# A change to a kernel

A Trainium2 kernel in raw Bass. Each change is traced through the code before it is run; then its result is given, and at the end why.

## The inputs

From the reference program:

~~~python
D_MODEL = 1024
BATCH = 1
SEQ = 1024
DEPTH = 1
PLE_DIM = 256
EPS = 1e-6
HG_HEADS = 4
HG_DK = 128
HG_DV = 128
HG_WIDTH = HG_HEADS * HG_DK
HG_CHUNK = 64
RET_HEADS = 4
RET_DK = 128
RET_DV = 256
RET_QK_WIDTH = RET_HEADS * RET_DK
RET_V_WIDTH = RET_HEADS * RET_DV
RET_CHUNK = 128
ROPE_BASE = 10000.0
IN_SPLITS = [HG_WIDTH, HG_WIDTH, HG_WIDTH, HG_WIDTH,
             RET_QK_WIDTH, RET_QK_WIDTH, RET_V_WIDTH, RET_V_WIDTH,
             D_MODEL, D_MODEL]
IN_TOTAL = sum(IN_SPLITS)
N_GROUPS = 4
EXPERTS_PER_GROUP = 8
N_EXPERTS = N_GROUPS * EXPERTS_PER_GROUP
TOP_K_IN_GROUP = 2
D_EXPERT = 256
kernel_name = 'hybrid_hgrn2_retention_hmoe_block'
_drawn_inputs = setup_inputs
def setup_inputs(seed: int = 0) -> dict:
    key = jax.random.key(seed)
    ks = jax.random.split(key, 24)
    f32 = jnp.float32
    def nrm(k, shape, fan):
        return jax.random.normal(k, shape, f32) * (fan ** -0.5)
    def gain(k, shape):
        return 1.0 + 0.02 * jax.random.normal(k, shape, f32)
    return {
        'x': jax.random.normal(ks[0], (BATCH, SEQ, D_MODEL), f32),
        'p': jax.random.normal(ks[1], (DEPTH, BATCH, SEQ, PLE_DIM), f32),
        'mix_norm': gain(ks[2], (DEPTH, D_MODEL)),
        'w_in': nrm(ks[3], (DEPTH, D_MODEL, IN_TOTAL), D_MODEL),
        'hg_lb_logits': 0.5 * jax.random.normal(ks[4], (DEPTH + 1, HG_WIDTH), f32),
        'hg_norm': gain(ks[5], (DEPTH, HG_DV)),
        'ret_norm': gain(ks[6], (DEPTH, RET_DV)),
        'w_branch_a': nrm(ks[7], (DEPTH, HG_WIDTH, D_MODEL), HG_WIDTH),
        'w_branch_b': nrm(ks[8], (DEPTH, RET_V_WIDTH, D_MODEL), RET_V_WIDTH),
        'w_out': nrm(ks[9], (DEPTH, D_MODEL, D_MODEL), D_MODEL),
        'ffn_norm': gain(ks[10], (DEPTH, D_MODEL)),
        'w_router_group': nrm(ks[11], (DEPTH, D_MODEL, N_GROUPS), D_MODEL),
        'b_router_group': 0.01 * jax.random.normal(ks[12], (DEPTH, N_GROUPS), f32),
        'w_router_expert': nrm(ks[13], (DEPTH, D_MODEL, N_EXPERTS), D_MODEL),
        'b_router_expert': 0.01 * jax.random.normal(ks[14], (DEPTH, N_EXPERTS), f32),
        'w_expert_gate': nrm(ks[15], (DEPTH, N_EXPERTS, D_MODEL, D_EXPERT), D_MODEL),
        'w_expert_up': nrm(ks[16], (DEPTH, N_EXPERTS, D_MODEL, D_EXPERT), D_MODEL),
        'w_expert_down': nrm(ks[17], (DEPTH, N_EXPERTS, D_EXPERT, D_MODEL), D_EXPERT),
        'ple_norm': gain(ks[18], (DEPTH, D_MODEL)),
        'w_ple_gate': nrm(ks[19], (DEPTH, D_MODEL, D_MODEL), D_MODEL),
        'w_ple_proj': nrm(ks[20], (DEPTH, PLE_DIM, D_MODEL), PLE_DIM),
        'final_norm': gain(ks[21], (D_MODEL,)),
    }
def setup_inputs(seed=0):
    import zlib
    import numpy as np
    out = dict(_drawn_inputs(seed))
    spreads = {}
    factors = {'hg_norm': 10.97,
     'ret_norm': 11.892,
     'b_router_group': 6.343,
     'b_router_expert': 14.468,
     'ple_norm': 64.0,
     'final_norm': 7.563,
     'ffn_norm': 3.167}
    for name, (base, spread) in spreads.items():
        noise = np.random.default_rng([zlib.crc32(name.encode()), seed]).standard_normal(out[name].shape)
        drawn = base * np.exp(spread * noise) if base else spread * noise
        out[name] = __import__('jax').numpy.asarray(drawn.astype(out[name].dtype))
    for name, factor in factors.items():
        out[name] = (out[name] * factor).astype(out[name].dtype)
    return out
~~~

## The kernel

This version passes the check below. Parts that the changes do not touch are left out, as marked.

~~~python
from contextlib import ExitStack
import numpy as np
import concourse.bass as bass
import concourse.mybir as mybir
F32 = mybir.dt.float32
F32R = mybir.dt.float32r
I32 = mybir.dt.int32
ALU = mybir.AluOpType
ACT = mybir.ActivationFunctionType
AX = mybir.AxisListType
P = 128
S = 1024
D = 1024
KT = D // P
TT = S // P
HALF = 512
EPS = 1e-6
HG_HEADS, HG_DK, HG_DV = 4, 128, 128
HG_CHUNK = 64
HG_NC = S // HG_CHUNK
RET_HEADS, RET_DK, RET_DV = 4, 128, 256
HG_W = HG_HEADS * HG_DV
# ... lines 23 to 28 stand in the diff
RV = RK + RET_QK
RGATE = RV + RET_V
GA = RGATE + RET_V
GB = GA + D
# ... lines 33 to 36 left out
DE = 256
# ... lines 38 to 44 left out
CHUNKS = 3 * EXPERTS
FINALS = 6
RAW_AT = (64, 192, 88, 96, 120, 128, 136, 72, 80, 144, 184)
HI_AT = (46, 54, 104, 112)
# ... lines 49 to 54 stand in the diff
    def add(self, ins):
        ins.then_inc(self.sem, 1)
        self.n += 1
        return self.n
    def wait(self, n=None):
        self.eng.wait_ge(self.sem, self.base + (self.n if n is None else n))
# ... lines 61 to 63 left out
def over(eng, n, body):
    body(0)
    if n > 2:
        with eng.Fori(1, n - 1) as i:
            body(i)
    if n > 1:
        body(n - 1)
def at(i, n):
    return isinstance(i, int) and i == n
def first(i):
    return at(i, 0)
def bc(ap, dim, n):
    a = ap.unsqueeze(dim)
    shape = list(a.shape)
    shape[dim] = n
# ... lines 79 to 87 left out
        self.nc, self.stage, self.ctx = nc, stage, ExitStack()
# ... lines 89 to 92 left out
    def sb(self, name, shape, dt=F32):
        return self.ctx.enter_context(self.nc.sbuf_tensor(f"{self.stage}_{name}", shape, dt))
    def ps(self, name, shape):
        return self.ctx.enter_context(self.nc.psum_tensor(f"{self.stage}_{name}", shape, F32))
    def sem(self, name):
        self.sems.append(self.nc.alloc_semaphore(f"{self.stage}_{name}"))
        return self.sems[-1]
    def block(self):
        return self.ctx.enter_context(self.nc.Block())
def three_passes(nc, out, parts):
    n = len(parts)
    for k, (sh, sl, mh, ml) in enumerate(parts):
        nc.tensor.matmul(out, sh, mh, start=(k == 0), stop=False)
        nc.tensor.matmul(out, sh, ml, start=False, stop=False)
        mm = nc.tensor.matmul(out, sl, mh, start=False, stop=(k == n - 1))
    return mm
class Ring:
    def __init__(self, nc, m, kt, w, used, per=1, name="w", slots=None, asked=None, split=None):
        self.nc = nc
        self.raw, self.hi, self.lo = slots or Ring.slots(m, kt, w, name)
        self.asked = asked is not None
        self.loaded = asked or [m.sem(f"{name}_loaded{u}") for u in range(2)]
        self.hi_ok, self.lo_ok = split or (m.sem(name + "_hi_ok"), m.sem(name + "_lo_ok"))
        self.used, self.per = used, per
    @staticmethod
    def slots(m, kt, w, name, raw=None):
        return (raw or m.sb(name + "_raw", [P, 2, kt, w]), m.sb(name + "_hi", [P, 2, kt, w], F32R),
                m.sb(name + "_lo", [P, 2, kt, w], F32R))
    def ask(self, sp, blocks, sources, loaded):
        sp.wait_ge(self.lo_ok, blocks)
        for u in range(2):
            sp.dma_start(self.raw[:, u], sources[u]).then_inc(loaded[u], 16)
    def load(self, sp, i, u, src, kt=KT):
        if first(i) and self.asked:
            return
        if not first(i):
            sp.wait_ge(self.lo_ok, 2 * i - 1 + u)
        sp.dma_start(self.raw[:, u, 0:kt], src).then_inc(self.loaded[u], 16)
    def split_hi(self, act, i, u, kt=KT):
        act.wait_ge(self.loaded[u], 16 * i + 16)
        if not first(i):
            act.wait_ge(self.used, self.per * (2 * i - 1 + u))
        self.nc.scalar.copy(self.hi[:, u, 0:kt], self.raw[:, u, 0:kt]).then_inc(self.hi_ok, 1)
    def split_lo(self, dve, i, u, kt=KT):
        dve.wait_ge(self.hi_ok, 2 * i + u + 1)
        self.nc.vector.tensor_tensor(self.lo[:, u, 0:kt], self.raw[:, u, 0:kt],
                                     self.hi[:, u, 0:kt].bitcast(F32), ALU.subtract).then_inc(self.lo_ok, 1)
def normalised_values(nc, dram, kept):
    W, BLOCKS, QUARTERS = 512, (HI, RV, RV + 512), 4
    KQ = KT // QUARTERS
    with Memory(nc, "vals") as m:
        values, hT_hi, hT_lo, ident = kept["values"], kept["hT_hi"], kept["hT_lo"], kept["ident"]
# ... lines 145 to 151 left out
        turned = kept["sums"][:].rearrange("p u a b -> p u (a b)").rearrange("p u (k c) -> p u k c", c=P)
        sums = m.ps("sums", [P, 4, W])
        x_in = [m.sem(f"x_in{t}") for t in range(TT)]
        w_in = [m.sem(f"w_in{n}") for n in range(QUARTERS)]
        consts = m.sem("consts")
        summed, mean_ok, rooted, rstd_ok = m.sem("summed"), m.sem("mean_ok"), m.sem("rooted"), m.sem("rstd_ok")
        scaled, turned_ok, hT_hi_ok, hT_lo_ok = m.sem("scaled"), m.sem("turned_ok"), m.sem("hT_hi_ok"), m.sem("hT_lo_ok")
# ... lines 159 to 203 left out
            def square(t):
                act.wait_ge(x_in[t], 16)
                if t:
                    act.wait_ge(summed, t)
                nc.scalar.activation(ring_raw[:, 0].rearrange("p k c -> p (k c)"), x(t), ACT.Square,
                                     accum_out=stat[:, 0, t:t + 1]).then_inc(summed, 1)
# ... lines 210 to 304 left out
        def _(pe):
            def turn(t):
                for half in range(2):
                    pe.wait_ge(scaled, 2 * t + half + 1)
                    if t >= 2:
                        pe.wait_ge(hT_lo_ok, 2 * (t - 2) + half + 1)
                    for k in range(4 * half, 4 * half + 4):
                        mm = nc.tensor.transpose(turned[:, t % 2, k, :], x(t)[:, k * P:(k + 1) * P], ident[:])
                    mm.then_inc(turned_ok, 1)
# ... lines 314 to 330 left out
            for t in range(TT):
                products(0, t)
                if t + 2 < TT:
                    turn(t + 2)
            for b in (1, 2):
                for t in range(TT):
# ... lines 337 to 343 stand in the diff
    for half in halves:
        cols = slice(half * HALF, (half + 1) * HALF)
        mm = three_passes(nc, sums[:, half, :],
# ... lines 347 to 350 left out
def hgrn_heads(nc, dram, kept):
# ... lines 352 to 354 left out
    with Memory(nc, "hgrn") as m:
# ... lines 356 to 366 left out
        sums = kept["sums"]
        pairs = m.ps("pairs", [P, 2, TT, HG_CHUNK])
        turned = [m.ps("turned0", [P, 4, P]), m.ps("turned1", [P, 4, P])]
        consts, bound_d, bound, zeroed = m.sem("consts"), m.sem("bound_d"), m.sem("bound"), m.sem("zeroed")
        projected, sig, f_ok, k_ok = m.sem("projected"), m.sem("sig"), m.sem("f_ok"), m.sem("k_ok")
# ... lines 372 to 375 left out
        out_ok, out_stored = m.sem("out_ok"), m.sem("out_stored")
        ring = Ring(nc, m, KT, P, projected, slots=kept["weight_slots"], asked=kept["asked"]["hgrn"],
                    split=kept["hgrn_split"])
        values, ident = kept["values"], kept["ident"]
        w_in = dram["w_in"].rearrange("(k p) c -> p k c", p=P)
# ... lines 381 to 645 left out
                output(i, 1)
# ... lines 647 to 652 stand in the diff
        q_in = m.sb("q_in", [P, S])
# ... lines 654 to 661 left out
        sums = kept["sums"]
# ... lines 663 to 667 left out
        projected, copied, swap_ok = m.sem("projected"), m.sem("copied"), m.sem("swap_ok")
        parts, rot_ok, q_in_ok = m.sem("parts"), m.sem("rot_ok"), m.sem("q_in_ok")
        k_turned, k_tok_ok = m.sem("k_turned"), m.sem("k_tok_ok")
# ... lines 671 to 676 stand in the diff
        w_in = dram["w_in"].rearrange("(k p) c -> p k c", p=P)
# ... lines 678 to 689 stand in the diff
                sp.wait_ge(copied, 2 * i + 2)
                if i:
                    sp.wait_ge(rot_ok, 2 * i)
                sp.dma_start(swapped[0:H], raw[H:P]).then_inc(swap_ok, 16)
# ... lines 694 to 700 stand in the diff
                if i:
                    act.wait_ge(rot_ok, 2 * i)
                    act.wait_ge(swap_ok, 32 * i)
                    act.wait_ge(projected, 2 * i + u - 1)
                nc.scalar.copy(raw[:, u, :], sums[:, u].rearrange("p a b -> p (a b)")).then_inc(copied, 1)
# ... lines 706 to 708 left out
            def head(i):
                def keys(half):
# ... lines 711 to 723 stand in the diff
                                   outs[:]).then_inc(out_stored, 1)
            for i in range(RET_HEADS):
                head(i)
        @block.vector
        def _(dve):
# ... lines 729 to 742 left out
            def head(i):
                def score(half):
                    dve.wait_ge(paired, 2 * i + half + 1)
                    nc.vector.tensor_tensor(scores[:, 4 * half:4 * half + 4, :], pairs[:],
                                            intra[:, i:i + 1, :].to_broadcast([P, 4, P]), ALU.mult).then_inc(scored, 1)
                def states(g):
                    dve.wait_ge(kv_ok, 4 * i + g + 1)
                    for c in range(2 * g, min(2 * g + 2, SU)):
                        if c:
                            dve.wait_ge(state_ok, SU * i + c)
# ... lines 753 to 785 stand in the diff
            def chunk(t, c):
# ... lines 787 to 789 left out
            def head(i):
# ... lines 791 to 797 left out
                def pair(half):
                    if half or i:
                        pe.wait_ge(scored, 2 * i + half)
                    for j in range(4):
                        c = 4 * half + j
                        mm = nc.tensor.matmul(pairs[:, j, :], chunk(rot[:, 1, :], c), chunk(rot[:, 0, :], c),
                                              start=True, stop=True)
                    mm.then_inc(paired, 1)
# ... lines 806 to 849 left out
            for i in range(RET_HEADS):
# ... lines 851 to 990 stand in the diff
    def at(self, name, kib, shape, dt=F32):
        return self.nc.alloc_sbuf_tensor_at(f"two_{name}", shape, dt, offset=self.start + int(kib * 1024))
    def pair(self, name, kib, shape):
        return self.at(name + "_raw", kib, shape), self.at(name + "_lo", kib, shape, F32R)
class ExpertRing:
    def __init__(self, nc, m, board):
        self.nc = nc
        self.slots = [board.pair(f"chunk{n}", kib, [P, CHUNK]) for n, kib in enumerate(RAW_AT)]
        self.his = [board.at(f"hi{n}", kib, [P, CHUNK], F32R) for n, kib in enumerate(HI_AT)]
        self.landed = [m.sem(f"landed{n}") for n in range(SLOTS)]
        self.hi_ok, self.lo_ok, self.used = m.sem("ring_hi_ok"), m.sem("ring_lo_ok"), m.sem("ring_used")
# ... lines 1002 to 1021 left out
    def load(self, sp, dram, n):
        if n >= SLOTS:
            sp.wait_ge(self.used, n - SLOTS + 1)
        c = self.chunk_at(n)
        sp.dma_start(self.raw(n)[:], dram["w_e"][c * P:(c + 1) * P, :]).then_inc(self.landed[n % SLOTS], 16)
    def wait_landed(self, eng, n):
        eng.wait_ge(self.landed[n % SLOTS], 16 * (n // SLOTS) + 16)
    def split_hi(self, act, n):
        self.wait_landed(act, n)
        if n >= HI_SLOTS:
            act.wait_ge(self.used, n - HI_SLOTS + 1)
        self.nc.scalar.copy(self.high(n)[:], self.raw(n)[:]).then_inc(self.hi_ok, 1)
    def split_lo(self, dve, n):
        dve.wait_ge(self.hi_ok, n + 1)
        self.nc.vector.tensor_tensor(self.low(n)[:], self.raw(n)[:], self.high(n)[:].bitcast(F32),
                                     ALU.subtract).then_inc(self.lo_ok, 1)
def second_part(nc, dram, kept, out):
    KA, KB = HG_W // P, RET_V // P
    R = GROUPS + EXPERTS
    T, G, E, N = TT, GROUPS, EXPERTS, PER_GROUP
    KD = DE // P
    KP = PLE // P
    last = KT - 1
    with Memory(nc, "two") as m:
        board = Board(nc, kept["start"])
        ident = kept["ident"]
        m.sb("room", [P, int(ROOM * 256)])
        banks = m.ps("banks", [P, 8, HALF])
        def banks_at(first_bank, n):
# ... lines 1051 to 1059 stand in the diff
        kts = [KT, KT, KA, KB]
        m_hi, (m_raw, m_lo) = board.at("m_hi", 0, [P, KT, S], F32R), board.pair("m", 32, [P, KT, S])
# ... lines 1062 to 1074 left out
        sq = board.at("sq", 136, [P, D])
# ... lines 1076 to 1109 left out
        turned_ok, copied = ([m.sem(f"{n}{part}") for part in range(2)] for n in ("turned_ok", "copied"))
        routed = m.sem("routed")
        summed, mean_ok, rooted, rstd_ok = m.sem("summed"), m.sem("mean_ok"), m.sem("rooted"), m.sem("rstd_ok")
# ... lines 1113 to 1121 left out
        silu = board.at("silu", 40, [P, 2, DE])
        hT_hi, hT_lo = board.at("hT2_hi", 42, [P, 2, KD, P], F32R), board.at("hT2_lo", 44, [P, 2, KD, P], F32R)
# ... lines 1124 to 1128 left out
        silu_ok, h_ok, h_turned = m.sem("silu_ok"), m.sem("h_ok"), m.sem("h_turned")
        hT_hi_ok, hT_lo_ok, y_ok = m.sem("hT_hi_ok"), m.sem("hT_lo_ok"), m.sem("y_ok")
# ... lines 1131 to 1151 left out
        gate = board.at("gate", 0, [P, D])
# ... lines 1153 to 1163 left out
        LAST_PARTS = [(slice(0, HALF), 2, 6, 0), (slice(HALF, HALF + 256), 3, 7, 0), (slice(HALF + 256, D), 4, 7, 256)]
# ... lines 1165 to 1168 left out
        def slot(c, n):
            return 2 * c + n // 2, n % 2
# ... lines 1171 to 1178 left out
        def further(eng, n, before, body, after=None):
# ... lines 1180 to 1188 left out
        def _(dve):
            V = nc.vector
            def gated_by(c, n, half=None):
                part = sig[:, n] if half is None else sig[:, n, half * HALF:(half + 1) * HALF]
                sums = banks_at(4 + 2 * n, 2) if half is None else banks[:, 4 + 2 * n + half, :]
                dve.wait_ge(multiplied, products(c, 2 + n, 1 if half is None else half))
                dve.wait_ge(sig_ok, 2 * c + n + 1)
                V.tensor_tensor(part, sums, part, ALU.mult).then_inc(gated, 1)
            def wo_split(n, ks, count):
                dve.wait_ge(wo_hi_ok, count)
                V.tensor_tensor(wo_lo[n][:, ks, :], wo_raw[n][:, ks, :], wo_hi[n][:, ks, :].bitcast(F32),
                                ALU.subtract).then_inc(wo_lo_ok, 1)
# ... lines 1201 to 1209 stand in the diff
                gated_by(c, 1)
                dve.wait_ge(gated, 2 * c + 2)
                V.tensor_tensor(sig[:, 0], sig[:, 0], sig[:, 1], ALU.add).then_inc(merged_ok, 1)
# ... lines 1213 to 1589 left out
        def _(sp):
            def load(c, n):
                i, u = slot(c, n)
                src = [w_in[:, :, bass.ds(GA + c * P, P)], w_in[:, :, bass.ds(GB + c * P, P)],
                       w_a[:, :, bass.ds(c * P, P)], w_b[:, :, bass.ds(c * P, P)]][n]
                ring.load(sp, i, u, src, kts[n])
            w_out = dram["w_out"].rearrange("(k p) c -> p k c", p=P)
# ... lines 1597 to 1607 stand in the diff
                    sp.wait_ge(merged_ok, c + 1)
                    sp.dma_start(dram["merged"][bass.ds(c * P, P), :], sig[:, 0]).then_inc(merged_out, 16)
            over(sp, KT, tile)
            sp.wait_ge(merged_out, 16 * last)
            sp.wait_ge(multiplied, products(last, 1, 1))
            for k in range(last):
                sp.dma_start(m_raw[:, k], dram["merged"][k * P:(k + 1) * P, :]).then_inc(m_in[k], 16)
            sp.wait_ge(multiplied, products(last, 3, 1))
            for t in range(TT):
                sp.dma_start(x2[:, t, :], dram["x"][t * P:(t + 1) * P, :]).then_inc(x_in[t], 16)
            for n in (1, 2):
                c, width = wo_cols[n]
# ... lines 1620 to 1650 left out
            def spill(j):
                sp.wait_ge(chunks.used, CHUNKS + j)
                e = sp.value_load(owner_i[0:1, bass.ds(j, 1)], min_val=0, max_val=EXPERTS - 1)
                src = dram["w_e"][0:CHUNKS * P, :].rearrange("(e c p) n -> e p c n", p=P, c=3)[bass.ds(e, 1)].rearrange(
# ... lines 1655 to 1677 left out
            sp.wait_ge(last_stored, 16)
# ... lines 1679 to 1685 stand in the diff
                    if n:
                        act.wait_ge(merged_ok, c)
                    else:
# ... lines 1689 to 1698 stand in the diff
            def wo_split(n, ks):
                A.copy(wo_hi[n][:, ks, :], wo_raw[n][:, ks, :]).then_inc(wo_hi_ok, 1)
            act.wait_ge(ring.lo_ok, 4 * KT)
            act.wait_ge(wo_in[0], 16)
            wo_split(0, slice(0, KT))
            def m_split(k):
                act.wait_ge(m_in[k], 16)
                A.copy(m_hi[:, k], m_raw[:, k]).then_inc(m_hi_ok, 1)
# ... lines 1707 to 1720 left out
            def square(t, half):
                act.wait_ge(evicted, 8 + t + 1 if half else 4 + t // 2 + 1)
                if t or half:
                    act.wait_ge(summed, 2 * t + half)
                cols = slice(half * HALF, (half + 1) * HALF)
                A.activation(sq[:, cols], x2[:, t, cols], ACT.Square, scale=D ** -0.5,
                             accum_out=stat[:, half, t:t + 1]).then_inc(summed, 1)
            def copy(t, part):
                act.wait_ge(turned_ok[part], t + 1)
                if t >= 2:
                    act.wait_ge(routed, t - 1)
                A.copy(whole[:, t % 2, 4 * part:4 * part + 4, :], banks[:, part, :].rearrange("p (k t) -> p k t", t=P)
                       ).then_inc(copied[part], 1)
# ... lines 1734 to 1873 left out
                def square(n):
                    cols = LAST_PARTS[n][0]
                    act.wait_ge(summed4, 2 * t + n)
                    act.wait_ge(mixed, 4 * t + 2 * n + 2)
                    A.activation(sq3[:, cols], x2[:, t, cols], ACT.Square, scale=D ** -0.5,
                                 accum_out=stat[:, (4, 5, 0)[n], t:t + 1]).then_inc(summed4, 1)
# ... lines 1880 to 1956 left out
                nc.gpsimd.memset(stat[:, 0, :], 0.0).then_inc(results_ok, 1)
# ... lines 1958 to 1967 stand in the diff
                        three_passes(nc, banks[:, 2 * n + half, :], [
                            (ring.hi[:, u, k, :], ring.lo[:, u, k, :], kept["hT_hi"][:, k, cols], kept["hT_lo"][:, k, cols])
                            for k in range(KT)]).then_inc(multiplied, 1)
# ... lines 1971 to 1983 left out
            def project(n, t, sums, waits=False, between=None):
                for k in range(KT):
# ... lines 1986 to 1991 left out
                    hi, lo = (a[:, k, t * P:(t + 1) * P] for a in (m_hi, m_lo))
# ... lines 1993 to 2256 left out
    scale = RET_DK ** -0.5
# ... lines 2258 to 2270 left out
def build(nc, dram, out):
    dram = dict(dram)
# ... lines 2273 to 2276 left out
    with Memory(nc, "kept") as top:
        kept = {"ident": top.sb("ident", [P, P])}
        with Memory(nc, "mix") as mix:
            kept["start"] = nc.sbuf_base
            kept["hT_hi"] = mix.sb("hT_hi", [P, KT, S], F32R)
            kept["hT_lo"] = mix.sb("hT_lo", [P, KT, S], F32R)
# ... lines 2283 to 2301 stand in the diff
           ffn_norm, w_router_group, b_router_group, w_router_expert, b_router_expert,
           w_expert_gate, w_expert_up, w_expert_down, ple_norm, w_ple_gate, w_ple_proj, final_norm):
    def turned(v):
# ... lines 2305 to 2329 left out
    dram = {n: nc.dram_tensor(n, a.shape, mybir.dt.from_np(a.dtype), kind="ExternalInput").ap()
            for n, a in arrays.items()}
# ... lines 2332 to 2335 left out
~~~

## The check

Each version is built for the chip and then run in the instruction-level simulator with its race detector on. The run must end, and the outputs must be finite and agree with the reference within bounds. A version can fail by a data race, a semaphore race, a deadlock, NaN or inf, wrong values, a read of memory that it has not written, or a refusal by the build. The simulator fills memory that was never written with NaN and refuses most reads of bytes that still belong to an earlier tile.

## Change 1, to the kernel above

~~~diff
--- before.py
+++ after.py
@@ -23,6 +23,7 @@
 RET_QK = RET_HEADS * RET_DK
 RET_V = RET_HEADS * RET_DV
 VW = HG_W + RET_V
+HEADS = HG_HEADS + RET_HEADS
 HQ, HF, HI, HGATE = 0, HG_W, 2 * HG_W, 3 * HG_W
 RQ = 4 * HG_W
 RK = RQ + RET_QK
@@ -49,6 +50,7 @@
 SLOTS, HI_SLOTS = len(RAW_AT), len(HI_AT)
 LEAD = 2
 ROOM_AT, ROOM = 184, 23.3125
+RSTD_AT = 206
 class Steps:
     def __init__(self, eng, sem, base=0):
         self.eng, self.sem, self.base, self.n = eng, sem, base, 0
@@ -337,7 +339,7 @@
                     products(b, t)
 def first_weights(dram, stage):
     w_in = dram["w_in"].rearrange("(k p) c -> p k c", p=P)
-    cols = {"hgrn": (HF, HQ), "reten": (RQ + P, RK + P), "gate": (HGATE, HGATE + P), "merge": (GA, GB)}[stage]
+    cols = {"hgrn": (HF, HQ), "reten": (RQ + P, RK + P), "gate": (HGATE + 2 * P, HGATE + 3 * P)}[stage]
     return [w_in[:, :, c:c + P] for c in cols]
 def project_block(nc, pe, ring, kept, i, u, sums, per_done, halves=(0, 1)):
     pe.wait_ge(ring.lo_ok, 2 * i + u + 1)
@@ -647,6 +649,9 @@
 def retention_heads(nc, dram, kept):
     NC = TT
     with Memory(nc, "reten") as m:
+        SUMS = TT // RET_HEADS
+        sq = m.sb("sq", [P, 2, HALF])
+        mean, root, rstd = m.sb("mean", [P, TT, HEADS - 1]), m.sb("root", [P, TT, HEADS - 1]), kept["rstd"]
         raw = m.sb("raw", [P, 2, S])
         swapped = m.sb("swapped", [P, 2, S])
         rot = m.sb("rot", [P, 2, S])
@@ -671,6 +676,8 @@
         paired, scored = m.sem("paired"), m.sem("scored")
         kv_ok, state_ok = m.sem("kv_ok"), m.sem("state_ok")
         out_ok, out_stored = m.sem("out_ok"), m.sem("out_stored")
+        squared, reduced = m.sem("squared"), m.sem("reduced")
+        means, rooted, rstd_ok = m.sem("means"), m.sem("rooted"), kept["rstd_ok"]
         ring = Ring(nc, m, KT, P, projected, slots=kept["weight_slots"], asked=kept["asked"]["reten"],
                     split=kept["reten_split"])
         values, ident = kept["values"], kept["ident"]
@@ -678,12 +685,24 @@
         SU = NC - 1
         H = P // 2
         block = m.block()
+        def parts_of(i):
+            parts = [(values[:, t, 0:HG_W], mean[:, t, 0:HG_HEADS], HG_DV) for t in range(SUMS * i, SUMS * i + SUMS)]
+            if i:
+                col = HG_W + (i - 1) * RET_DV
+                parts += [(values[:, 2 * g:2 * g + 2, col:col + RET_DV], mean[:, 2 * g:2 * g + 2, HG_HEADS + i - 1], RET_DV)
+                          for g in range(4)]
+            return parts
+        def parts_before(i):
+            return sum(len(parts_of(n)) for n in range(i))
         @block.sync
         def _(sp):
             for tile, name in ((cos, "cos"), (sin, "sin"), (intra, "ret_intra"), (inter, "ret_inter"),
                                (to_state, "ret_to_state"), (decay, "ret_decay")):
                 sp.dma_start(tile[:], dram[name]).then_inc(consts, 16)
             def head(i):
+                if i + 2 == RET_HEADS:
+                    ring.load(sp, i + 1, 0, w_in[:, :, HGATE:HGATE + P])
+                    ring.load(sp, i + 1, 1, w_in[:, :, HGATE + P:HGATE + 2 * P])
                 if i + 2 < RET_HEADS:
                     ring.load(sp, i + 1, 0, w_in[:, :, RQ + (i + 2) * RET_DK:RQ + (i + 3) * RET_DK])
                     ring.load(sp, i + 1, 1, w_in[:, :, RK + (i + 2) * RET_DK:RK + (i + 3) * RET_DK])
@@ -694,7 +713,7 @@
                 sp.dma_start(swapped[H:P], raw[0:H]).then_inc(swap_ok, 16)
             for i in range(RET_HEADS):
                 head(i)
-            ring.ask(sp, 2 * RET_HEADS - 2, first_weights(dram, "gate"), kept["asked"]["gate"])
+            ring.ask(sp, 2 * RET_HEADS, first_weights(dram, "gate"), kept["asked"]["gate"])
         @block.scalar
         def _(act):
             def copies(i, u):
@@ -711,13 +730,28 @@
                     act.wait_ge(k_turned, 2 * i + half + 1)
                     nc.scalar.activation(k_tok[:, 4 * half:4 * half + 4, :], keys_ps[:], ACT.Copy,
                                          scale=to_state[:, i:i + 1]).then_inc(k_tok_ok, 1)
+                for n, (src, _, _) in enumerate(parts_of(i), parts_before(i)):
+                    if n >= 2:
+                        act.wait_ge(reduced, n - 1)
+                    if n == parts_before(i) + SUMS:
+                        act.wait_ge(out_stored, 4 * i)
+                    to = sq[:, n % 2, :]
+                    nc.scalar.activation(to if len(src.shape) == 2 else to.rearrange("p (t c) -> p t c", t=2), src,
+                                         ACT.Square).then_inc(squared, 1)
                 keys(0)
                 keys(1)
                 for u in range(2):
                     if i + 1 < RET_HEADS:
                         copies(i + 1, u)
-                    if i + 2 < RET_HEADS:
-                        ring.split_hi(act, i + 1, u)
+                        if i + 2 <= RET_HEADS:
+                            ring.split_hi(act, i + 1, u)
+                    else:
+                        act.wait_ge(kept["asked"]["gate"][u], 16)
+                        act.wait_ge(projected, 2 * RET_HEADS - 1 + u)
+                        nc.scalar.copy(ring.hi[:, u], ring.raw[:, u]).then_inc(kept["gate_split"][0], 1)
+                if i + 1 == RET_HEADS:
+                    act.wait_ge(means, 2)
+                    nc.scalar.activation(root[:], mean[:], ACT.Sqrt).then_inc(rooted, 1)
                 for g in range(4):
                     act.wait_ge(out_ok, 4 * i + g + 1)
                     nc.scalar.copy(values[:, 2 * g:2 * g + 2, HG_W + i * RET_DV:HG_W + (i + 1) * RET_DV],
@@ -753,33 +787,49 @@
                         nc.vector.scalar_tensor_tensor(out=state[:, c + 1, :], in0=state[:, c, :],
                                                        scalar=decay[:, i:i + 1], in1=kv[:, c % 2, :],
                                                        op0=ALU.mult, op1=ALU.add).then_inc(state_ok, 1)
+                def reduce():
+                    for n, (_, to, width) in enumerate(parts_of(i), parts_before(i)):
+                        dve.wait_ge(squared, n + 1)
+                        nc.vector.reduce_sum(to, sq[:, n % 2, :].rearrange("p (h c) -> p h c", c=width),
+                                             AX.X).then_inc(reduced, 1)
                 if i:
                     dve.wait_ge(out_ok, 4 * i)
                 dve.wait_ge(rot_ok, 2 * i + 1)
                 nc.vector.tensor_tensor(q_in[:].rearrange("p (n c) -> p n c", c=P),
                                         rot[:, 0, :].rearrange("p (n c) -> p n c", c=P),
                                         inter[:, i:i + 1, :].to_broadcast([P, NC, P]), ALU.mult).then_inc(q_in_ok, 1)
+                reduce()
                 score(0)
                 score(1)
-                if i + 2 < RET_HEADS:
+                if i + 1 == RET_HEADS:
+                    dve.wait_ge(reduced, parts_before(RET_HEADS))
+                    for cols, width in ((slice(0, HG_HEADS), HG_DV), (slice(HG_HEADS, HEADS - 1), RET_DV)):
+                        nc.vector.tensor_scalar(mean[:, :, cols], mean[:, :, cols], 1.0 / width, EPS,
+                                                ALU.mult, ALU.add).then_inc(means, 1)
+                if i + 1 < RET_HEADS:
                     ring.split_lo(dve, i + 1, 0)
                 states(0)
                 states(1)
                 if i + 1 < RET_HEADS:
                     by_cos(i + 1)
                 states(2)
-                if i + 2 < RET_HEADS:
+                if i + 1 < RET_HEADS:
                     ring.split_lo(dve, i + 1, 1)
                 states(3)
                 if i + 1 < RET_HEADS:
                     by_sin(i + 1)
+                else:
+                    for u in range(2):
+                        dve.wait_ge(kept["gate_split"][0], u + 1)
+                        nc.vector.tensor_tensor(ring.lo[:, u], ring.raw[:, u], ring.hi[:, u].bitcast(F32),
+                                                ALU.subtract).then_inc(kept["gate_split"][1], 1)
+                    dve.wait_ge(rooted, 1)
+                    nc.vector.reciprocal(rstd[:, :, 0:HEADS - 1], root[:]).then_inc(rstd_ok, 1)
             for i in range(RET_HEADS):
                 head(i)
         @block.tensor
         def _(pe):
             def project(i, u, halves=(0, 1)):
-                if i >= RET_HEADS:
-                    return
                 if 0 in halves:
                     pe.wait_ge(copied, 2 * i - 1 + u)
                 project_block(nc, pe, ring, kept, i - 1, u, sums[:, u], projected, halves)
@@ -851,140 +901,153 @@
                 head(i)
 def gate_heads(nc, dram, kept):
     NJ = VW // P
-    HG_PAIRS = HG_W // (2 * P)
-    HEADS = HG_HEADS + RET_HEADS
+    HG_BLOCKS = HG_W // P
     with Memory(nc, "gate") as m:
         values, y_hi, y_lo, ident = kept["values"], kept["y_hi"], kept["y_lo"], kept["ident"]
-        sq = m.sb("sq", [P, VW])
-        mean, root, rstd = (m.sb(n, [P, TT, HEADS]) for n in ("mean", "root", "rstd"))
+        rstd, rstd_ok = kept["rstd"], kept["rstd_ok"]
+        sq = m.sb("sq", [P, 2, HALF])
+        mean, root = m.sb("mean", [P, TT]), m.sb("root", [P, TT])
         hg_gain, ret_gain = m.sb("hg_gain", [P, 1]), m.sb("ret_gain", [P, 2])
         scaled = m.sb("scaled", [P, TT, P])
         silu = m.sb("silu", [P, S])
         y = m.sb("y", [P, S])
-        gates = m.ps("gates", [P, 2, 2, HALF])
+        gates = kept["sums"]
         turned = m.ps("turned", [P, 2, TT, P])
         consts = m.sem("consts")
         squared, reduced = m.sem("squared"), m.sem("reduced")
-        means, rooted, rstd_ok = m.sem("means"), m.sem("rooted"), m.sem("rstd_ok")
+        means, rooted = m.sem("means"), m.sem("rooted")
         projected, scaled_ok, turned_ok = m.sem("projected"), m.sem("scaled_ok"), m.sem("turned_ok")
         silu_ok, y_ok, hi_ok, lo_ok = m.sem("silu_ok"), m.sem("y_ok"), m.sem("hi_ok"), m.sem("lo_ok")
-        ring = Ring(nc, m, KT, P, projected, slots=kept["weight_slots"], asked=kept["asked"]["gate"])
+        ring = Ring(nc, m, KT, P, projected, slots=kept["weight_slots"], asked=kept["asked"]["gate"],
+                    split=kept["gate_split"])
+        merge_asked, (merge_hi, merge_lo), multiplied = kept["merge_asked"], kept["merge_split"], kept["multiplied"]
         w_in = dram["w_in"].rearrange("(k p) c -> p k c", p=P)
         block = m.block()
-        def is_hg(i):
-            return isinstance(i, int) and i < HG_PAIRS
-        def over_pairs(eng, body):
-            for i in range(HG_PAIRS):
-                body(i)
-            with eng.Fori(HG_PAIRS, NJ // 2 - 1) as i:
-                body(i)
-            body(NJ // 2 - 1)
-        def is_last(i, u):
-            return at(i, NJ // 2 - 1) and u == 1
+        def of_ring(t):
+            return (t - 2) // 2, t % 2
         @block.sync
         def _(sp):
             sp.dma_start(hg_gain[:], dram["hg_norm"]).then_inc(consts, 16)
             sp.dma_start(ret_gain[:], dram["ret_norm"]).then_inc(consts, 16)
-            def pair(i):
-                for u in range(2):
-                    col = HGATE + (2 * i + u) * P if is_hg(i) else RGATE + (2 * i + u - HG_W // P) * P
-                    ring.load(sp, i, u, w_in[:, :, bass.ds(col, P)])
-            over_pairs(sp, pair)
-            ring.ask(sp, NJ, first_weights(dram, "merge"), kept["asked"]["merge"])
+            for t in range(4, NJ):
+                col = HGATE + t * P if t < HG_BLOCKS else RGATE + (t - HG_BLOCKS) * P
+                ring.load(sp, *of_ring(t), w_in[:, :, col:col + P])
+            for u, col in enumerate((GA, GB)):
+                sp.wait_ge(ring.lo_ok, NJ - 3 + u)
+                sp.dma_start(ring.raw[:, u], w_in[:, :, col:col + P]).then_inc(merge_asked[u], 16)
+            for u, (name, kt) in enumerate((("w_a", HG_W // P), ("w_b", RET_V // P))):
+                sp.wait_ge(merge_lo, u + 1)
+                src = dram[name].rearrange("(k p) c -> p k c", p=P)[:, :, 0:P]
+                sp.dma_start(ring.raw[:, u, 0:kt], src).then_inc(merge_asked[u], 16)
         @block.scalar
         def _(act):
-            ring.split_hi(act, 0, 0)
-            ring.split_hi(act, 0, 1)
-            def squares(t):
-                for n, (a, b) in enumerate(((0, HG_W), (HG_W, VW))):
-                    if not first(t):
-                        act.wait_ge(reduced, 2 * t - 1 + n)
-                    nc.scalar.activation(sq[:, a:b], values[:, bass.ds(t, 1), a:b].rearrange("p o c -> p (o c)"),
-                                         ACT.Square).then_inc(squared, 1)
-            over(act, TT, squares)
-            act.wait_ge(means, 2)
-            nc.scalar.activation(root[:], mean[:], ACT.Sqrt).then_inc(rooted, 1)
-            def pair(i):
-                for u in range(2):
-                    t = 2 * i + u
-                    act.wait_ge(projected, t + 1)
-                    if not (first(i) and u == 0):
-                        act.wait_ge(y_ok, t)
-                    nc.scalar.activation(silu[:], gates[:, u].rearrange("p a b -> p (a b)"),
-                                         ACT.Silu).then_inc(silu_ok, 1)
-                    if not at(i, NJ // 2 - 1):
-                        ring.split_hi(act, i + 1, u)
-                    act.wait_ge(y_ok, t + 1)
-                    nc.scalar.copy(y_hi[:, :, bass.ds(t * P, P)],
-                                   y[:].rearrange("p (a b) -> p a b", b=P)).then_inc(hi_ok, 1)
-            over_pairs(act, pair)
+            def square(g):
+                if g >= 2:
+                    act.wait_ge(reduced, g - 1)
+                nc.scalar.activation(sq[:, g % 2, :].rearrange("p (t c) -> p t c", t=2),
+                                     values[:, 2 * g:2 * g + 2, VW - RET_DV:VW], ACT.Square).then_inc(squared, 1)
+            def split(t):
+                u = t % 2
+                if t < NJ:
+                    ring.split_hi(act, *of_ring(t))
+                elif t < NJ + 2:
+                    act.wait_ge(merge_asked[u], 16)
+                    act.wait_ge(projected, t - 3)
+                    nc.scalar.copy(ring.hi[:, u], ring.raw[:, u]).then_inc(merge_hi, 1)
+                elif t == NJ + 2:
+                    act.wait_ge(merge_asked[u], 32)
+                    act.wait_ge(multiplied, 2)
+                    nc.scalar.copy(ring.hi[:, u, 0:HG_W // P], ring.raw[:, u, 0:HG_W // P]).then_inc(merge_hi, 1)
+            for t in range(NJ):
+                if t >= 2:
+                    act.wait_ge(projected, t - 1)
+                if t:
+                    act.wait_ge(y_ok, t)
+                nc.scalar.activation(silu[:], gates[:, t % 2].rearrange("p a b -> p (a b)"), ACT.Silu).then_inc(silu_ok, 1)
+                if t < 2:
+                    square(2 * t)
+                    square(2 * t + 1)
+                act.wait_ge(y_ok, t + 1)
+                nc.scalar.copy(y_hi[:, :, t * P:(t + 1) * P],
+                               y[:].rearrange("p (a b) -> p a b", b=P)).then_inc(hi_ok, 1)
+                if t == 2:
+                    act.wait_ge(means, 1)
+                    nc.scalar.activation(root[:], mean[:], ACT.Sqrt).then_inc(rooted, 1)
+                split(t + 4)
         @block.vector
         def _(dve):
-            ring.split_lo(dve, 0, 0)
-            ring.split_lo(dve, 0, 1)
-            def sums(t):
-                dve.wait_ge(squared, 2 * t + 1)
-                nc.vector.reduce_sum(mean[:, bass.ds(t, 1), 0:HG_HEADS].rearrange("p o h -> p (o h)"),
-                                     sq[:, 0:HG_W].rearrange("p (h c) -> p h c", c=HG_DV), AX.X).then_inc(reduced, 1)
-                dve.wait_ge(squared, 2 * t + 2)
-                nc.vector.reduce_sum(mean[:, bass.ds(t, 1), HG_HEADS:HEADS].rearrange("p o h -> p (o h)"),
-                                     sq[:, HG_W:VW].rearrange("p (h c) -> p h c", c=RET_DV), AX.X).then_inc(reduced, 1)
-            over(dve, TT, sums)
-            dve.wait_ge(reduced, 2 * TT)
-            nc.vector.tensor_scalar(mean[:, :, 0:HG_HEADS], mean[:, :, 0:HG_HEADS], 1.0 / HG_DV, EPS,
-                                    ALU.mult, ALU.add).then_inc(means, 1)
-            nc.vector.tensor_scalar(mean[:, :, HG_HEADS:HEADS], mean[:, :, HG_HEADS:HEADS], 1.0 / RET_DV, EPS,
-                                    ALU.mult, ALU.add).then_inc(means, 1)
-            dve.wait_ge(rooted, 1)
-            nc.vector.reciprocal(rstd[:], root[:]).then_inc(rstd_ok, 1)
-            dve.wait_ge(rstd_ok, 1)
+            def scale(t):
+                if t:
+                    dve.wait_ge(turned_ok, t)
+                head = t if t < HG_BLOCKS else HG_HEADS + (t - HG_BLOCKS) // 2
+                if head == HEADS - 1:
+                    dve.wait_ge(rstd_ok, 2)
+                nc.vector.tensor_tensor(scaled[:], values[:, :, t * P:(t + 1) * P],
+                                        rstd[:, :, head:head + 1].to_broadcast([P, TT, P]), ALU.mult).then_inc(scaled_ok, 1)
+            def reduce(g):
+                dve.wait_ge(squared, g + 1)
+                nc.vector.reduce_sum(mean[:, 2 * g:2 * g + 2], sq[:, g % 2, :].rearrange("p (t c) -> p t c", t=2),
+                                     AX.X).then_inc(reduced, 1)
+            def split(t):
+                u = t % 2
+                if t < NJ:
+                    ring.split_lo(dve, *of_ring(t))
+                elif t <= NJ + 2:
+                    kt = KT if t < NJ + 2 else HG_W // P
+                    dve.wait_ge(merge_hi, t - NJ + 1)
+                    nc.vector.tensor_tensor(ring.lo[:, u, 0:kt], ring.raw[:, u, 0:kt], ring.hi[:, u, 0:kt].bitcast(F32),
+                                            ALU.subtract).then_inc(merge_lo, 1)
+            scale(0)
             dve.wait_ge(consts, 32)
-            def scale(i, u):
-                t = 2 * i + u
-                if not (first(i) and u == 0):
-                    dve.wait_ge(turned_ok, t)
-                head = bass.ds(t, 1) if is_hg(i) else bass.ds(i - HG_PAIRS + HG_HEADS, 1)
-                nc.vector.tensor_tensor(scaled[:], values[:, :, bass.ds(t * P, P)],
-                                        rstd[:, :, head].to_broadcast([P, TT, P]), ALU.mult).then_inc(scaled_ok, 1)
-            scale(0, 0)
-            def pair(i):
-                for u in range(2):
-                    t = 2 * i + u
-                    if not at(i, NJ // 2 - 1):
-                        ring.split_lo(dve, i + 1, u)
-                    if not is_last(i, u):
-                        scale(i + u, 1 - u)
-                    dve.wait_ge(silu_ok, t + 1)
-                    dve.wait_ge(turned_ok, t + 1)
-                    if not (first(i) and u == 0):
-                        dve.wait_ge(lo_ok, t)
-                        dve.wait_ge(hi_ok, t)
-                    nc.vector.scalar_tensor_tensor(
-                        out=y[:], in0=turned[:, u].rearrange("p a b -> p (a b)"),
-                        scalar=hg_gain[:, 0:1] if is_hg(i) else ret_gain[:, u:u + 1],
-                        in1=silu[:], op0=ALU.mult, op1=ALU.mult).then_inc(y_ok, 1)
-                    dve.wait_ge(hi_ok, t + 1)
-                    nc.vector.tensor_tensor(y_lo[:, bass.ds(t, 1), :].rearrange("p o (a b) -> p (o a) b", b=P),
-                                            y[:].rearrange("p (a b) -> p a b", b=P),
-                                            y_hi[:, :, bass.ds(t * P, P)].bitcast(F32), ALU.subtract).then_inc(lo_ok, 1)
-            over_pairs(dve, pair)
+            for t in range(NJ):
+                if t + 1 < NJ:
+                    scale(t + 1)
+                if t < 2:
+                    reduce(2 * t)
+                    reduce(2 * t + 1)
+                dve.wait_ge(silu_ok, t + 1)
+                dve.wait_ge(turned_ok, t + 1)
+                if t:
+                    dve.wait_ge(lo_ok, t)
+                    dve.wait_ge(hi_ok, t)
+                gain = hg_gain[:, 0:1] if t < HG_BLOCKS else ret_gain[:, t % 2:t % 2 + 1]
+                nc.vector.scalar_tensor_tensor(out=y[:], in0=turned[:, t % 2].rearrange("p a b -> p (a b)"), scalar=gain,
+                                               in1=silu[:], op0=ALU.mult, op1=ALU.mult).then_inc(y_ok, 1)
+                if t == 2:
+                    dve.wait_ge(reduced, 4)
+                    nc.vector.tensor_scalar(mean[:], mean[:], 1.0 / RET_DV, EPS, ALU.mult, ALU.add).then_inc(means, 1)
+                dve.wait_ge(hi_ok, t + 1)
+                nc.vector.tensor_tensor(y_lo[:, t, :].rearrange("p (a b) -> p a b", b=P),
+                                        y[:].rearrange("p (a b) -> p a b", b=P),
+                                        y_hi[:, :, t * P:(t + 1) * P].bitcast(F32), ALU.subtract).then_inc(lo_ok, 1)
+                if t == 2:
+                    dve.wait_ge(rooted, 1)
+                    nc.vector.reciprocal(rstd[:, :, HEADS - 1], root[:]).then_inc(rstd_ok, 1)
+                split(t + 4)
         @block.tensor
         def _(pe):
-            project_block(nc, pe, ring, kept, 0, 0, gates[:, 0], projected)
-            def pair(i):
-                for u in range(2):
-                    t = 2 * i + u
-                    if not is_last(i, u):
-                        if not (first(i) and u == 0):
-                            pe.wait_ge(silu_ok, t)
-                        project_block(nc, pe, ring, kept, i + u, 1 - u, gates[:, 1 - u], projected)
-                    if not first(i):
-                        pe.wait_ge(y_ok, t - 1)
-                    pe.wait_ge(scaled_ok, t + 1)
-                    for j in range(TT):
-                        mm = nc.tensor.transpose(turned[:, u, j, :], scaled[:, j, :], ident[:])
-                    mm.then_inc(turned_ok, 1)
-            over_pairs(pe, pair)
+            def turn(t):
+                pe.wait_ge(scaled_ok, t + 1)
+                if t >= 2:
+                    pe.wait_ge(y_ok, t - 1)
+                for j in range(TT):
+                    mm = nc.tensor.transpose(turned[:, t % 2, j, :], scaled[:, j, :], ident[:])
+                mm.then_inc(turned_ok, 1)
+            def project(t):
+                pe.wait_ge(silu_ok, t - 1)
+                if t < NJ:
+                    project_block(nc, pe, ring, kept, *of_ring(t), gates[:, t % 2], projected)
+                    return
+                u = t - NJ
+                pe.wait_ge(merge_lo, u + 1)
+                for half in range(2):
+                    cols = slice(half * HALF, (half + 1) * HALF)
+                    three_passes(nc, gates[:, u, half, :], [
+                        (ring.hi[:, u, k, :], ring.lo[:, u, k, :], kept["hT_hi"][:, k, cols], kept["hT_lo"][:, k, cols])
+                        for k in range(KT)]).then_inc(multiplied, 1)
+            for t in range(NJ):
+                turn(t)
+                project(t + 2)
 class Board:
     def __init__(self, nc, start):
         self.nc, self.start = nc, start
@@ -1051,9 +1114,10 @@
             return banks[:, first_bank:first_bank + n, :].rearrange("p a b -> p (a b)")
         y_hi, y_lo = kept["y_hi"], kept["y_lo"]
         sig = board.at("sig", 184, [P, 2, S])
-        multiplied = m.sem("multiplied")
+        multiplied = kept["multiplied"]
         sig_ok, gated, merged_ok, merged_out = (m.sem(n) for n in ("sig_ok", "gated", "merged_ok", "merged_out"))
-        ring = Ring(nc, m, KT, P, multiplied, per=2, slots=kept["weight_slots"], asked=kept["merge_asked"])
+        ring = Ring(nc, m, KT, P, multiplied, per=2, slots=kept["weight_slots"], asked=kept["merge_asked"],
+                    split=kept["merge_split"])
         w_in = dram["w_in"].rearrange("(k p) c -> p k c", p=P)
         w_a = dram["w_a"].rearrange("(k p) c -> p k c", p=P)
         w_b = dram["w_b"].rearrange("(k p) c -> p k c", p=P)
@@ -1201,9 +1265,8 @@
             def m_split(k):
                 dve.wait_ge(m_hi_ok, k + 1)
                 V.tensor_tensor(m_lo[:, k], m_raw[:, k], m_hi[:, k].bitcast(F32), ALU.subtract).then_inc(m_lo_ok, 1)
-            ring.split_lo(dve, 0, 0)
             def tile(c):
-                for n in range(1, 4):
+                for n in range(3 if first(c) else 1, 4):
                     ring.split_lo(dve, *slot(c, n), kt=kts[n])
                 gated_by(c, 0)
                 ring.split_lo(dve, *slot(c + 1, 0))
@@ -1597,11 +1660,10 @@
             sp.dma_start(wo_raw[0][:], w_out[:, :, 0:256]).then_inc(wo_in[0], 16)
             for tile, name in ((iota, "iota"), (desc, "desc"), (ids, "pair_ids"), (ple_gain, "ple_norm")):
                 sp.dma_start(tile[:], dram[name]).then_inc(consts, 16)
-            load(0, 0)
-            load(0, 1)
             def tile(c):
-                load(c, 2)
-                load(c, 3)
+                if not first(c):
+                    load(c, 2)
+                    load(c, 3)
                 if not at(c, last):
                     load(c + 1, 0)
                     load(c + 1, 1)
@@ -1679,7 +1741,6 @@
         @block.scalar
         def _(act):
             A = nc.scalar
-            ring.split_hi(act, 0, 0)
             def sigmoid(c, n):
                 act.wait_ge(multiplied, products(c, n, 1))
                 if not first(c):
@@ -1689,10 +1750,14 @@
                         act.wait_ge(merged_out, 16 * c)
                 A.activation(sig[:, n], banks_at(2 * n, 2), ACT.Sigmoid).then_inc(sig_ok, 1)
             def tile(c):
-                ring.split_hi(act, *slot(c, 1))
+                if first(c):
+                    ring.split_hi(act, *slot(c, 3), kt=kts[3])
+                else:
+                    ring.split_hi(act, *slot(c, 1))
                 for n in range(2):
                     sigmoid(c, n)
-                    ring.split_hi(act, *slot(c, 2 + n), kt=kts[2 + n])
+                    if not first(c):
+                        ring.split_hi(act, *slot(c, 2 + n), kt=kts[2 + n])
                 if not at(c, last):
                     ring.split_hi(act, *slot(c + 1, 0))
             over(act, KT, tile)
@@ -1958,10 +2023,9 @@
         @block.tensor
         def _(pe):
             def tile(c):
-                for n in range(2):
+                for n in range(0 if first(c) else 2):
                     i, u = slot(c, n)
-                    if not first(c):
-                        pe.wait_ge(sig_ok, 2 * c - 1 + n)
+                    pe.wait_ge(sig_ok, 2 * c - 1 + n)
                     pe.wait_ge(ring.lo_ok, 2 * i + u + 1)
                     for half in range(2):
                         cols = slice(half * HALF, (half + 1) * HALF)
@@ -2283,19 +2347,23 @@
             kept["weight_slots"] = Ring.slots(mix, KT, P, "w")
             kept["asked"] = {stage: [mix.sem(f"{stage}_asked{u}") for u in range(2)]
                              for stage in ("hgrn", "reten", "gate")}
+            kept["rstd"] = nc.alloc_sbuf_tensor_at("kept_rstd", [P, TT, HEADS], F32, offset=kept["start"] + RSTD_AT * 1024)
             kept["merge_asked"] = [nc.alloc_semaphore(f"merge_asked{u}") for u in range(2)]
-            kept["asked"]["merge"] = kept["merge_asked"]
-            with Memory(nc, "heads") as heads:
-                kept["sums"] = heads.ps("sums", [P, 2, 2, HALF])
-                kept["values"] = heads.sb("values", [P, TT, VW])
-                kept["hgrn_split"] = [mix.sem("hgrn_split_hi"), mix.sem("hgrn_split_lo")]
-                kept["reten_split"] = [mix.sem("reten_split_hi"), mix.sem("reten_split_lo")]
-                normalised_values(nc, dram, kept)
-                hgrn_heads(nc, dram, kept)
-                retention_heads(nc, dram, kept)
-            kept["y_hi"] = mix.sb("y_hi", [P, TT, VW], F32R)
-            kept["y_lo"] = mix.sb("y_lo", [P, VW // P, S], F32R)
-            gate_heads(nc, dram, kept)
+            kept["merge_split"] = [nc.alloc_semaphore(f"merge_split_{part}") for part in ("hi", "lo")]
+            kept["multiplied"] = nc.alloc_semaphore("multiplied")
+            kept["rstd_ok"] = mix.sem("rstd_ok")
+            for stage in ("hgrn", "reten", "gate"):
+                kept[f"{stage}_split"] = [mix.sem(f"{stage}_split_{part}") for part in ("hi", "lo")]
+            with Memory(nc, "front") as front:
+                kept["sums"] = front.ps("sums", [P, 2, 2, HALF])
+                with Memory(nc, "heads") as heads:
+                    kept["values"] = heads.sb("values", [P, TT, VW])
+                    normalised_values(nc, dram, kept)
+                    hgrn_heads(nc, dram, kept)
+                    retention_heads(nc, dram, kept)
+                kept["y_hi"] = mix.sb("y_hi", [P, TT, VW], F32R)
+                kept["y_lo"] = mix.sb("y_lo", [P, VW // P, S], F32R)
+                gate_heads(nc, dram, kept)
             Memory.recycle(nc)
             second_part(nc, dram, kept, out)
 def layout(x, p, mix_norm, w_in, hg_lb_logits, hg_norm, ret_norm, w_branch_a, w_branch_b, w_out,
~~~

### Trace

1. The diff in order.
 - Constants: `HEADS` = 8 becomes global; `RSTD_AT = 206`.
 - `first_weights`: "gate" now returns columns `HGATE+2P`, `HGATE+3P`; "merge" is gone.
 - Retention: new `sq` (4 KiB), `mean`, `root` [P,8,7]; semaphores `squared`, `reduced`, `means`, `rooted`; kept `rstd`, `rstd_ok`. Ring block 3 now loads the gate weights for t=0,1; weights for t=2,3 are split into the ring under `gate_split`; `project` loses its early return.
 - Gate: unrolled over 12 blocks; `gates = kept["sums"]`; only the last head's norm remains; two merge products of c=0 are computed, and w_a is split here.
 - Second part: `multiplied` and the ring split semaphores are inherited; the first trip skips the work already done.
 - `build`: a "front" Memory holds `sums` through gate; `rstd` has a fixed address; new kept semaphores.

2. Space. `rstd` is 8*8*4 = 256 B at start+206 KiB. The board already reaches 184+23.3125 = 207.3125 KiB from the same start, so the end at 206.25 fits. Does a live tensor reach it? Gate: 32+32+24 (mix) + 48 + 48 = 184, plus `sq` 4, `scaled` 4, `silu` 4, `y` 4 and tiny vectors, about 200.2. Retention: 88+48 = 136, plus 4, 0.44, 8, 8, 8, 4 = 168.4; lines 654 to 661 are left out, but the operands used there (cos, sin, intra, inter, k_tok, scores, state) suggest about 28 more, under 206. No overlap follows from printed lines.

3. PSUM. `front` holds `sums` [P,2,2,512], 4 banks, and gate adds `turned`, 4 banks: 8 exactly. `sums` is the first PSUM allocation, so banks 0-3; second part's `banks` covers all 8.

4. Retention squares. Head 0 has parts n=0,1; heads 1 to 3 have 6 each, so 20 in all. `act.wait_ge(reduced, n - 1)` at n=2 needs reduction 0, the last reader of slot 0. At head 1, n=2+2=4 waits `out_stored` 4, which ACT's own four copies of head 0 raise. Shapes: the HG part is [P,512] to `mean[:, t, 0:4]`; the retention part is [P,2,256] to [P,2]. Columns 4..6 are written for i=1..3, so all 56 entries exist before `tensor_scalar`, which waits `reduced` 20. ScalarE and VectorE queues are not trusted for read-after-write, and each such read has a semaphore.

5. Can ACT's squares and DVE's `reduce()` block each other? DVE before `reduce` waits `out_ok` 4i and `rot_ok` 2i+1, both fed by earlier heads; PE's previous outputs depend on ACT copies that precede the squares. No edge goes back to the current head's keys. Closed.

6. Ring in retention. At i=2, SP loads ring block 3; ACT `split_hi(3,u)` waits `projected` 5+u, that is block (2,u). DVE raises `lo_ok` to 8. PE `project(4,u)` waits `copied` 7+u (8 in total) and `lo_ok` 7+u, then gives `projected` 7+u. `ring.ask` at 8 then loads t=2,3. ACT's raw copy waits `asked` 16 and `projected` 7+u before overwriting `ring.hi[:, u]`; DVE's `ring.lo` write follows `gate_split[0]`. The `projected` values at head 3 are those that `copies` needs in ordinary heads, so the unseen PE order at 806 to 849 meets the same demand. `means` 2, then Sqrt, `rooted` 1, reciprocal: DVE signals before it waits.

7. Gate, trips. of_ring(2)=(0,0), of_ring(4)=(1,0), of_ring(11)=(4,1).
 t=0: Silu reads sums filled by `project(4,0)` in the previous block. PE `project(2)` waits `silu_ok` 1 and `lo_ok` 1 (retention gave 2). `split(4)` waits loaded 32 and `projected` 1.
 t=6: Silu waits `projected` 5 = project(6); `split(10)` waits `projected` 7 = project(8), issued on PE at t=6 after `silu_ok` 7. Met.
 t=8: `split(12)` waits merge_asked 16 and `projected` 9 = project(10), on PE at t=8. SP's GA load waits `lo_ok` 9, block t=10, split by DVE at t=6.
 t=10: project(12) waits `silu_ok` 11 and `merge_lo` 1; `split(14)` waits merge_asked 32 (w_a after `merge_lo` 1) and `multiplied` 2. No cycle.
 t=11: project(13), `merge_lo` 2; `split(15)` does nothing on either engine. Final merge_hi = merge_lo = 3, `multiplied` = 4.

8. Aliasing of `values` and `y_hi`. The y_hi write for column block t waits `y_ok` t+1, after scale(t) and its transpose. The new squares read columns 1280:1536 at t=0,1, before y_hi reaches 1280 at t=10. Clear. Weight columns: t=4 gives RGATE; `ret_gain[:, t%2]` and heads 4+(t-4)//2 agree.

9. The last head's norm: reduced 4, means 1, rooted 1, then `rstd[:, :, 7]`; scale(10) waits `rstd_ok` 2 (one from retention, one here). Columns 0..6 were written under the same handle before the block boundary. The DVE waits for `hi_ok` 3 at t=2, which ACT raises before its `means` wait. No loop.

10. Second part, c=0. ACT `split_hi(slot(0,3))`: (1,1), loaded[1] 32 = GB plus w_b, used 4; `hi_ok` becomes 4. DVE range(3,4) waits 4. PE n=2 waits `lo_ok` 3, n=3 waits 4. SP load(1,0) waits 3, load(1,1) waits 4. ACT slot(1,0): loaded[0] 48, used 6 = n=2 finished. The middle trip c=3 runs the unchanged waits on the same totals. At c=7, the loads for c+1 are skipped as before and `4*KT` = 32 low splits: 3+1+28 = 32. The removed first loads were no-ops for (0,0),(0,1) or are now done in gate.

11. Does Sigmoid of c=0 read the right PSUM bytes? It reads `banks_at(2n, 2)`, banks 0-3, written by PE as `gates[:, u, half, :]`, bank 2u+half. Same address, another tensor name. Values were fully written, with `multiplied` 2 and 4 awaited. The passing code also uses an old handle after a new allocation over it (`values` under `y_hi`), so an allocation alone does not spoil the bytes; a read under a different name is new, however. `Memory.recycle` is left out; the semaphores carried over come from `nc.alloc_semaphore`, outside a Memory.

12. Weighing. All counts and orders traced close. The riskiest new access is the Sigmoid read of `banks` 0-3 filled under `sums`; the bank mapping `banks[:, 2*n+half]` against `gates[:, u, half]` and the `multiplied` wait close it by address and order. The forecast is a pass, with a refused read of that renamed PSUM as the main remaining danger.

Verdict before the run: it passes the check (chance of passing: 70 in 100).

### Result

The version read memory that it had not written, or went out of bounds.

~~~text
RuntimeError: Attempt to read data for psum tensor two_banks (id: 11) accessed memory that's potentially conflicting with
  - front_sums (line 98, 
~~~

## Trying a fix

Step 11 found this name mismatch and step 12 kept it as the main danger. At c=0 Sigmoid's `banks_at(2 * n, 2)` reads `two_banks` bytes, but the gate stage wrote them as `front_sums`; the message is cut after its line 98. That read needs the writer's handle.

~~~diff
--- before.py
+++ after.py
@@ -1749,5 +1749,6 @@
                     else:
                         act.wait_ge(merged_out, 16 * c)
-                A.activation(sig[:, n], banks_at(2 * n, 2), ACT.Sigmoid).then_inc(sig_ok, 1)
+                sums = kept["sums"][:, n].rearrange("p a b -> p (a b)") if first(c) else banks_at(2 * n, 2)
+                A.activation(sig[:, n], sums, ACT.Sigmoid).then_inc(sig_ok, 1)
             def tile(c):
                 if first(c):
~~~

At c=0 the Sigmoid now reads the tensor that PE wrote in the gate stage; later trips read `banks`, which PE writes itself after `sig_ok`. The products of n=2 and n=3 at c=0 lie in banks 4 to 7 and already use `banks` on both sides. No count or space changes. The risk is the use of `sums` after "front" closes, which `values` does already in SBUF, or a later fault that the refusal hid. A pass is likely. Chance of passing: 85 in 100.

The patched version passed the check.

The run confirms that this read was the refused one; the patched version was not run on a chip. Nothing of the change is given up. If `sums` lies in banks 0 to 3, as step 3 reasons, the patch only renames the read: same bytes, same `multiplied` wait. It then quiets the check and mends nothing that a chip would meet. That the products of n=2 and n=3 are written through `banks` is a guess at left-out lines, though the pass agrees with it.

## Why change 1 failed

The check's text supplies the rule: most reads of bytes that still belong to an earlier tile are refused, and this Sigmoid read was one of them. Here the `multiplied` wait before the read did not change that. Before the change the tensor engine computed n=0 and n=1 of the first trip through `banks` too, so writer and reader shared a tensor. By the Trainium skill's PSUM page, nothing resets PSUM data within a process, so the products would still be in the banks.

The trace in hindsight. Step 11 reached the very read and noted "a read under a different name is new". Just before, it had argued from `values` under `y_hi` that an allocation alone does not spoil the bytes. That is true but does not cover this read: `values` is read through its own old handle, whereas here a new handle reads bytes that only the old one wrote. Equal addresses and a met `multiplied` wait prove place and order, not ownership. `front` closes before `second_part` is called, which the diff of `build` shows. Step 12 named a refused read as the main remaining danger, yet let the bank mapping and the wait "close it by address and order" and forecast a pass; the mapping only shows that the bytes coincide.

Step 6's phrase that `lo_ok` rises to 8 agrees with `ring.ask(sp, 2 * RET_HEADS, ...)`. Step 7's closing count of 3 for `merge_hi` and `merge_lo` and 4 for `multiplied` also holds.

To carry over. When a change moves a producer into an earlier stage, check that every read of the bytes it produces uses the tensor through which they were written; matching banks and a satisfied semaphore do not satisfy this simulator's ownership check.
